# A change to a kernel

A Trainium2 kernel in raw Bass. Each change is traced through the code before it is run; then its result is given, and at the end why.

## The inputs

From the reference program:

~~~python
D_MODEL = 1024
BATCH = 1
SEQ = 1024
DEPTH = 1
DEC_BATCH = 1
DEC_SEQ = 64
PAST_LEN = 256
CHUNK = 64
HEAD_DIM = 64
QBLOCK = 128
EPS = 1e-6
A_HEADS = 4
B_HEADS = 4
B_KV_HEADS = 2
B_WINDOW = 128
B_PREV_CHUNKS = B_WINDOW // CHUNK
C_HEADS = 4
C_QK_DIM = HEAD_DIM // 2
D_HEADS = 4
D_PREV_CHUNKS = 8
D_BAND = D_PREV_CHUNKS * CHUNK
D_REL_CLIP = 128
T5_BUCKETS = 32
T5_MAX_DIST = 128
T5_HEADS = B_HEADS + C_HEADS
FFN_HIDDEN = -(-8 * D_MODEL // (3 * 256)) * 256
IN_SPLITS = (A_HEADS * HEAD_DIM, A_HEADS * HEAD_DIM, A_HEADS * HEAD_DIM,
             B_HEADS * HEAD_DIM, B_KV_HEADS * HEAD_DIM, B_KV_HEADS * HEAD_DIM,
             C_HEADS * HEAD_DIM, C_HEADS * HEAD_DIM, C_HEADS * HEAD_DIM,
             D_HEADS * HEAD_DIM, D_HEADS * HEAD_DIM, D_HEADS * HEAD_DIM)
IN_WIDTH = sum(IN_SPLITS)
MIX_WIDTH = (A_HEADS + B_HEADS + C_HEADS + D_HEADS) * HEAD_DIM
kernel_name = 'hybrid_stream_encoder_step'
F32 = jnp.float32
_drawn_inputs = setup_inputs
def setup_inputs(seed: int = 0) -> dict:
    key = jax.random.key(seed)
    ks = jax.random.split(key, 20)
    nrm = jax.random.normal
    lb = min(B_WINDOW, PAST_LEN)
    ld = min(D_BAND, PAST_LEN)
    return {
        'x_prompt': nrm(ks[0], (BATCH, SEQ, D_MODEL), F32),
        'x_sample': nrm(ks[1], (DEC_BATCH, DEC_SEQ, D_MODEL), F32),
        'cache_a_kv': nrm(ks[2], (DEPTH, DEC_BATCH, PAST_LEN, 2, A_HEADS, HEAD_DIM), F32),
        'cache_b_kv': nrm(ks[3], (DEPTH, DEC_BATCH, lb, 2, B_KV_HEADS, HEAD_DIM), F32),
        'cache_c_kv': nrm(ks[4], (DEPTH, DEC_BATCH, PAST_LEN, 2, C_HEADS, HEAD_DIM), F32),
        'cache_d_kv': nrm(ks[5], (DEPTH, DEC_BATCH, ld, 2, D_HEADS, HEAD_DIM), F32),
        'norm_attn_g': 1.0 + 0.02 * nrm(ks[6], (DEPTH, D_MODEL), F32),
        'w_in': nrm(ks[7], (DEPTH, D_MODEL, IN_WIDTH), F32) * D_MODEL ** -0.5,
        'w_out': nrm(ks[8], (DEPTH, MIX_WIDTH, D_MODEL), F32) * MIX_WIDTH ** -0.5,
        'b_sinks': 0.5 * nrm(ks[9], (DEPTH, B_HEADS), F32),
        'c_lambda': 0.1 * nrm(ks[10], (DEPTH, 4, C_QK_DIM), F32),
        'c_subln_g': 1.0 + 0.02 * nrm(ks[11], (DEPTH, HEAD_DIM), F32),
        'd_rel_bias': 0.1 * nrm(ks[12], (DEPTH, 2 * D_REL_CLIP + 1, D_HEADS), F32),
        't5_bias': 0.1 * nrm(ks[13], (T5_BUCKETS, T5_HEADS), F32),
        'norm_ffn_g': 1.0 + 0.02 * nrm(ks[14], (DEPTH, D_MODEL), F32),
        'w_gate': nrm(ks[15], (DEPTH, D_MODEL, FFN_HIDDEN), F32) * D_MODEL ** -0.5,
        'w_up': nrm(ks[16], (DEPTH, D_MODEL, FFN_HIDDEN), F32) * D_MODEL ** -0.5,
        'w_down': nrm(ks[17], (DEPTH, FFN_HIDDEN, D_MODEL), F32) * FFN_HIDDEN ** -0.5,
        'final_norm_g': 1.0 + 0.02 * nrm(ks[18], (D_MODEL,), F32),
    }
def setup_inputs(seed=0):
    import zlib
    import numpy as np
    out = dict(_drawn_inputs(seed))
    spreads = {}
    factors = {'norm_attn_g': 2.732,
     'b_sinks': 64.0,
     'c_lambda': 5.618,
     'c_subln_g': 6.926,
     'd_rel_bias': 8.0,
     'norm_ffn_g': 4.244,
     'final_norm_g': 8.433,
     'cache_a_kv': 2.687}
    for name, (base, spread) in spreads.items():
        noise = np.random.default_rng([zlib.crc32(name.encode()), seed]).standard_normal(out[name].shape)
        drawn = base * np.exp(spread * noise) if base else spread * noise
        out[name] = __import__('jax').numpy.asarray(drawn.astype(out[name].dtype))
    for name, factor in factors.items():
        out[name] = (out[name] * factor).astype(out[name].dtype)
    return out
~~~

## The kernel

This version passes the check below. Parts that the changes do not touch are left out, as marked.

~~~python
from contextlib import ExitStack
import numpy as np
import concourse.bass as bass
from concourse import mybir
F32 = mybir.dt.float32
F32R = mybir.dt.float32r
ALU = mybir.AluOpType
ACT = mybir.ActivationFunctionType
AX = mybir.AxisListType.X
P = 128
D_MODEL = 1024
SEQ = 1024
DEC = 64
PAST = 256
ROWS = SEQ + DEC
NT = 9
ND = D_MODEL // P
IN_WIDTH = 2816
NIN = IN_WIDTH // P
FFN = 2816
NF = FFN // P
CHUNKS = [(0, 384), (384, 384), (768, 320)]
EPS = 1e-6
NEG = -1e30
LAM_INIT = 0.2
STRIP = 384
QT = {"A": 0, "B": 6, "C": 10, "D": 16}
KTILE = {"A": 2, "B": 8, "C": 12, "D": 18}
K_TILES = [2, 3, 8, 12, 13, 18, 19]
V_TILES = [4, 5, 9, 14, 15, 20, 21]
KC = {"A": 0, "B": 2, "C": 3, "D": 5}
ROW_OFF = {"A": 0, "B": 256, "C": 384, "D": 640}
KV_W = 896
O_TILES = [0, 1, 6, 7, 10, 11, 16, 17]
REACH = {"A": 99, "B": 1, "C": 99, "D": 4}
SAMPLE = 8
# ... lines 37 to 40 left out
        self.n, self.mixer, self.i, self.head, self.part = n, mixer, i, head, part
        self.rows = rows_of(i)
        own = PAST // P if i == SAMPLE else i
        self.first = max(0, own - REACH[mixer])
        self.past = own - self.first
        self.last_w = self.rows
        self.width = self.past * P + self.last_w
        self.blocks = self.past + 1
        self.q_col = i * P
        self.q_tile = QT[mixer] + head // 2
# ... lines 51 to 54 left out
        kv = head // 2 if mixer == "B" else head
        self.v_col = ROW_OFF[mixer] + 64 * kv
    def key_width(self, b):
        return P if b < self.past else self.last_w
def plan_jobs():
    jobs, units = [], []
    for mixer in "ABCD":
        for i in range(NT):
            for head in range(4):
                unit = []
# ... lines 65 to 69 left out
def build(nc, x_prompt, x_sample, cache_a, cache_b, cache_c, cache_d, norm_attn_g, w_in, w_out,
          b_sinks, c_lambda, c_subln_g, d_rel_bias, t5_bias, norm_ffn_g, w_gate, w_up, w_down,
          final_norm_g, bias_select, strips_dram,
          y_prompt, y_sample, a_kv_p, b_kv_p, c_kv_p, d_kv_p, a_kv_s, b_kv_s, c_kv_s, d_kv_s):
    jobs, units = plan_jobs()
    NJ, NU = len(jobs), len(units)
# ... lines 76 to 87 stand in the diff
        u = unit_at(r)
        return u if u is not None and units[u][0].head == 3 else None
    T_LAG, PV_LAG, NORM_LAG, OT_LAG = 2, 3, 4, 5
    for r in range(rounds):
# ... lines 92 to 102 stand in the diff
        def sb(name, shape, dt=F32, to=None):
            return (to or ctx).enter_context(nc.sbuf_tensor(name, shape, dt))
        acc = ctx.enter_context(nc.psum_tensor("acc", [P, 8 * 512], F32))
        def bank(b, width=512, rows=P, at=0):
            return acc[0:rows, b * 512 + at:b * 512 + at + width]
# ... lines 108 to 110 left out
        evac_scale = sb("evac_scale", [P, NIN])
# ... lines 112 to 114 left out
        rstd = sb("rstd", [P, 3 * NT])
        sinks = sb("sinks", [P, 4])
        lam = sb("lam", [P, 8])
# ... lines 118 to 124 stand in the diff
        xhi = sb("xhi", [P, ND, ROWS], F32R, x_split)
        xlo = sb("xlo", [P, ND, ROWS], F32R, x_split)
        x_split.close()
        r1 = ExitStack()
        v_rows = sb("v_rows", [P, NT, KV_W], F32, r1)
        v_cache = sb("v_cache", [P, 2, KV_W], F32, r1)
# ... lines 131 to 146 stand in the diff
        gu_stack.close()
# ... lines 148 to 163 stand in the diff
        win_lo = sb("win_lo", [P, 2, ND, P], F32R, p1)
        p1.close()
        p2 = ExitStack()
        k_cache = sb("k_cache", [P, 2, KV_W], F32, p2)
# ... lines 168 to 184 stand in the diff
        dn_lo = sb("dn_lo", [P, 2, D_MODEL], F32R)
# ... lines 186 to 198 stand in the diff
        consts_ready = sem("consts_ready")
        sq_done = sem("sq_done")
# ... lines 201 to 216 left out
        strip_copied = sem("strip_copied")
        strips_out = sem("strips_out")
        hankel_in = sem("hankel_in")
        prep_ready = sem("prep_ready")
        prep_act = sem("prep_act")
        prep_dve = sem("prep_dve")
        flip_ready = sem("flip_ready")
        swap_in = sem("swap_in")
        krow_out = [sem(f"krow_out{s}") for s in range(2)]
        vrow_out = sem("vrow_out")
        cache_moved = sem("cache_moved")
        bias_ready = sem("bias_ready")
        lam_step = sem("lam_step")
        lam_exp = sem("lam_exp")
        scores_ready = sem("scores_ready")
        vec_step = sem("vec_step")
        max_ready = sem("max_ready")
        exp_done = sem("exp_done")
        keep_masked = sem("keep_masked")
        keep_scanned = sem("keep_scanned")
# ... lines 237 to 250 stand in the diff
        wo_split = sem("wo_split")
        x1_loaded = [sem(f"x1_loaded{j}") for j in range(NT)]
# ... lines 253 to 260 left out
        xhi2_ready = sem("xhi2_ready")
        xlo2_ready = sem("xlo2_ready")
        raw_loaded = [sem(f"raw_loaded{s}") for s in range(6)]
        gu_hi_ready = sem("gu_hi_ready")
        gu_split = sem("gu_split")
# ... lines 266 to 285 left out
        wout_v = w_out.rearrange("l (d p) e -> p (l d) e", p=P)
# ... lines 287 to 295 left out
        width = {"A": 256, "B": 128, "C": 256, "D": 256}
# ... lines 297 to 303 left out
        N_KROW = [sum(kv_target(m, j) is not None for m in "ABCD") for j in range(NT)]
# ... lines 305 to 307 left out
        prep = []
        n_eng = {"act": 0, "dve": 0}
# ... lines 310 to 316 left out
        for b, lo, hi in ((0, 0, 2), (0, 3, 7), (1, 0, 4), (1, 4, 7)):
            add_prep("c", (b, lo, hi), "act")
        for pair in range(6):
            add_prep("f", pair, "dve")
# ... lines 321 to 340 stand in the diff
        def slot_free(eng, n):
            if n >= 4:
                eng.wait_ge(batch_ready, last_batch_of_unit[unit_of[n - 4]] + 1)
        @block.sync
        def _(sp):
# ... lines 346 to 354 left out
            sp.dma_start(sinks[:], bass.AP(b_sinks.tensor, 0, [[0, P], [1, 4]])).then_inc(consts_in, 16)
# ... lines 356 to 394 left out
            for j in range(NT):
                n = rows_of(j)
                sp.wait_ge(prep_act, 2 * (j + 1))
                sp.wait_ge(prep_dve, 2 * (j + 1))
                for m in "ABCD":
                    to = kv_target(m, j)
                    if to is not None:
                        at = ROW_OFF[m]
                        sp.dma_start(to[:, 0], k_rows[0:n, j % 2, at:at + width[m]]).then_inc(krow_out[j % 2], 16)
                        sp.dma_start(to[:, 1], v_rows[0:n, j, at:at + width[m]]).then_inc(vrow_out, 16)
            sp.wait_ge(prep_act, n_eng["act"])
# ... lines 406 to 416 stand in the diff
            def load_ffn(i, s):
                if s < 4:
                    src = (wg_v, wu_v)[s % 2][:, :, bass.ds((i * 2 + s // 2) * P, P)]
                    dst = ffn_raw[:, s].rearrange("p (d n) -> p d n", n=P)
                else:
                    src = wd_v[bass.ds((i * 2 + (s - 4)) * P, P), :]
                    dst = ffn_raw[:, s]
                sp.dma_start(dst, src).then_inc(raw_loaded[s], 16)
# ... lines 425 to 448 left out
        def _(pe):
            def split_product(out, a_hi, a_lo, b_hi, b_lo, first, last):
                pe.matmul(out, a_hi, b_hi, start=first, stop=False)
                pe.matmul(out, a_hi, b_lo, start=False, stop=False)
                return pe.matmul(out, a_lo, b_hi, start=False, stop=last)
# ... lines 454 to 497 left out
            for n, (kind, info, _, _) in enumerate(prep):
# ... lines 499 to 505 left out
                elif kind == "c":
                    b, lo, hi = info
                    pe.wait_ge(cache_in, 16 * 2 * N_CACHE_K)
                    for t, k in enumerate(range(lo, hi)):
                        mm = pe.transpose(bank(n % 4, P, at=t * P), k_cache[:, b, k * P:(k + 1) * P], ident[:])
                else:
                    pe.wait_ge(hankel_in, 48)
                    pe.wait_ge(flip_ready, 2)
                    mm = pe.matmul(bank(n % 4), flip, hankel[:, 2 * info:2 * info + 2], start=True, stop=True)
                mm.then_inc(prep_ready, 1)
            for n in range(len(prep) - 4, len(prep)):
                wait_prep(pe, n)
            pe.wait_ge(strip_copied, 3)
# ... lines 519 to 550 stand in the diff
                                          prob_slot[job.n % 4][0:job.rows, t * P:t * P + w],
                                          ident[0:job.rows, 0:job.rows])
                    mm.then_inc(batch_ready, 1)
            def values(u):
# ... lines 555 to 577 stand in the diff
                                      ident[0:job.rows, 0:job.rows])
                mm.then_inc(batch_ready, 1)
            for r in range(rounds):
                if r < NJ:
                    scores(jobs[r])
                if unit_at(r - T_LAG) is not None:
                    turn_probs(unit_at(r - T_LAG))
                if unit_at(r - PV_LAG) is not None:
                    values(unit_at(r - PV_LAG))
# ... lines 587 to 594 stand in the diff
                for half in range(2):
                    t = 2 * j + half
# ... lines 597 to 605 stand in the diff
            turn2(NT - 1)
            def ffn(i, first, last):
                for k in range(2):
                    pe.wait_ge(gu_split, i * 4 + (2 * k + 2))
                    for c, (at, n) in enumerate(CHUNKS):
# ... lines 611 to 622 left out
                        mm.then_inc(gu_ready, 1)
                pe.wait_ge(dn_split, i * 2 + 2)
                for j in range(NT):
                    n = rows_of(j)
                    pe.wait_ge(h_ready, i * 6 + (4 + j // 3))
                    for half in range(2):
# ... lines 629 to 633 left out
                        for k in range(2):
                            rows, cols = slice(j * P, j * P + n), slice(512 * half, 512 * half + 512)
                            mm = split_product(bank(4 + m % 4, 512, n), h_hi[:, k, rows], h_lo[:, k, rows],
                                               dn_hi[:, k, cols], dn_lo[:, k, cols], k == 0, k == 1)
                        mm.then_inc(down_ready, 1)
# ... lines 639 to 676 stand in the diff
                n = rows_of(j)
                act.activation(junk[0:n], src[0:n], ACT.Square, accum_out=sumsq[0:n, col:col + 1])\
                    .then_inc(done, 1)
            def high_part(t, src, dst, ready, done):
# ... lines 681 to 684 left out
                act.copy(dst[:, 4 * half:4 * half + 4, j * P:j * P + n],
                         src.rearrange("p (q n) -> p q n", n=P)[:, :, 0:n]).then_inc(done, 1)
# ... lines 687 to 705 left out
            for n, (kind, info, engine, _) in enumerate(prep):
# ... lines 707 to 709 left out
                if kind == "k":
                    j, at, tiles = info
                    if j >= 2 and at == 0:
                        act.wait_ge(krow_out[j % 2], 16 * sum(N_KROW[j % 2:j:2]))
# ... lines 714 to 716 left out
                else:
                    b, lo, hi = info
                    act.copy(kT_cache[:, lo:hi, b * P:(b + 1) * P],
                             bank(n % 4, P * (hi - lo)).rearrange("p (k n) -> p k n", n=P)).then_inc(prep_act, 1)
            def probabilities(job):
                slot_free(act, job.n)
                w, n = job.width, job.rows
                src = acc[0:n, 2 * (job.n % 2) * 512:2 * (job.n % 2) * 512 + w]
# ... lines 725 to 755 stand in the diff
                    if j >= 2:
                        act.wait_ge(xt2_ready, 2 * (j - 1))
                    square(j, x1[:, j], xs2[:, j % 2], NT + j, sq2_done)
# ... lines 759 to 761 left out
            def ffn(i, first, last):
                for q in range(6):
                    at, n = CHUNKS[q % 3]
# ... lines 765 to 767 left out
                    act.activation(silu[:, q % 2, 0:n], bank(2 * (q % 2), n), ACT.Silu).then_inc(silu_done, 1)
# ... lines 769 to 782 left out
        def _(dve):
            steps = [0]
            def step(ins):
                steps[0] += 1
                ins.then_inc(vec_step, 1)
                dve.wait_ge(vec_step, steps[0])
            def scale_rows(j, src, dst, ready, col, done):
                n = rows_of(j)
                dve.wait_ge(ready, j + 1)
                dve.tensor_scalar(dst[0:n], src[0:n], rstd[0:n, col:col + 1], None, ALU.mult).then_inc(done, 1)
            def gain(t, base, gains, dst, ready, hi_ready, lo_ready, done):
# ... lines 794 to 797 left out
                src = bank(base + t % 4).rearrange("p (q n) -> p q n", n=P)[:, :, 0:n]
                g = gains[:, 4 * half:4 * half + 4].rearrange("p (q o) -> p q o", o=1).to_broadcast([P, 4, n])
                dve.tensor_tensor(dst.rearrange("p (q n) -> p q n", n=P)[:, :, 0:n], src, g, ALU.mult)\
                    .then_inc(done, 1)
            def split_raw(raw, hi, lo, hi_sem, hi_count, done):
                dve.tensor_copy(hi, raw).then_inc(hi_sem, 1)
                dve.wait_ge(hi_sem, hi_count)
# ... lines 805 to 812 stand in the diff
                dve.wait_ge(win_loaded[s], (u - s) * 8 + 16)
                if not first:
# ... lines 815 to 824 left out
            with dve.Fori(1, NIN // 2) as i:
                for s in range(2):
                    split_win(i * 2 + s, s, False)
# ... lines 828 to 837 stand in the diff
                a, b = lam_in[:, 64 * k:64 * k + 32], lam_in[:, 64 * k + 32:64 * k + 64]
                step(dve.tensor_tensor(a, a, b, ALU.mult))
                dve.tensor_reduce(lam[:, k:k + 1], a, AX, ALU.add).then_inc(lam_step, 1)
            for n, (kind, info, engine, _) in enumerate(prep):
                if engine != "dve":
                    continue
                dve.wait_ge(prep_ready, n + 1)
                if kind == "v":
                    j, at, tiles = info
                    w = P * len(tiles)
                    dve.tensor_copy(v_rows[0:rows_of(j), j, at * P:at * P + w], bank(n % 4, w, rows_of(j)))\
                        .then_inc(prep_dve, 1)
                else:
# ... lines 851 to 864 stand in the diff
                base = 2 * (job.n % 2) * 512
# ... lines 866 to 882 stand in the diff
                if job.n >= 2:
                    dve.wait_ge(weights_ready, job.n - 1)
# ... lines 885 to 888 left out
            def combine(u):
                a, b = units[u]
                n = a.rows
                dve.wait_ge(exp_done, b.n + 1)
# ... lines 893 to 897 left out
                dve.scalar_tensor_tensor(e0, e1, row_inv[0:n, b.n:b.n + 1], e0, ALU.mult, ALU.add)\
                    .then_inc(combined, 1)
            def output(u):
                job = units[u][0]
                n = job.rows
# ... lines 903 to 909 stand in the diff
                    return
                if job.mixer in "BD":
                    step(dve.reciprocal(row_inv[0:n, job.n:job.n + 1], row_sum[0:n, job.n:job.n + 1]))
                dve.wait_ge(pv_done, u + 1)
                inv = row_inv[0:n, job.n:job.n + 1]
                if job.mixer in "BD":
                    dve.tensor_scalar(dst, src, inv, None, ALU.mult).then_inc(out_done, 1)
                    return
                step(dve.tensor_scalar(dst, src, inv, None, ALU.mult))
                if u - first_c >= 1:
                    dve.wait_ge(cvar_pow, u - first_c)
                dve.scalar_tensor_tensor(sq_small(n), dst, 1.0, dst, ALU.mult, ALU.mult,
                                         accum_out=c_var[0:n, 1:2]).then_inc(cvar_sum, 1)
                dve.wait_ge(cvar_pow, u - first_c + 1)
# ... lines 924 to 931 stand in the diff
                    scan(jobs[r - 1])
# ... lines 933 to 939 stand in the diff
                for e in range(ND):
                    dve.wait_ge(o_hi_ready, ND * c + e + 1)
                    dve.tensor_tensor(olo[:, e, at:at + n], hT[:, O_TILES[e], at:at + n],
# ... lines 943 to 949 stand in the diff
                    n = rows_of(j)
                    dve.wait_ge(x1_loaded[j], 16)
                    for half in range(2):
# ... lines 953 to 955 left out
                        dve.tensor_tensor(part, bank(t % 4, 512, n), part, ALU.add).then_inc(x1_added, 1)
# ... lines 957 to 1087 left out
    cols = np.arange(STRIP - 1)
# ... lines 1089 to 1113 left out
    for i, shape in enumerate(_OUTS):
# ... lines 1115 to 1118 left out
~~~

## The check

Each version is built for the chip and then run in the instruction-level simulator with its race detector on. The run must end, and the outputs must be finite and agree with the reference within bounds. A version can fail by a data race, a semaphore race, a deadlock, NaN or inf, wrong values, a read of memory that it has not written, or a refusal by the build. The simulator fills memory that was never written with NaN and refuses most reads of bytes that still belong to an earlier tile.

## Change 1, to the kernel above

~~~diff
--- before.py
+++ after.py
@@ -76,12 +76,7 @@
     unit_of = {job.n: u for u, unit in enumerate(units) for job in unit}
     ends = {unit[-1].n: u for u, unit in enumerate(units)}
     batches = {}
-    copied = {"dve": 0, "act": 0}
     rounds = NJ + 6
-    def add_batch(key, mixer):
-        engine = "dve" if mixer == "A" else "act"
-        batches[key] = (len(batches), engine, copied[engine])
-        copied[engine] += 1
     def unit_at(r):
         return ends.get(r)
     def block_at(r):
@@ -92,11 +87,14 @@
         u = unit_at(r - T_LAG)
         if u is not None:
             for b in range(-(-units[u][0].blocks // 4)):
-                add_batch(("p", u, b), units[u][0].mixer)
+                batches[("p", u, b)] = len(batches)
         u = block_at(r - OT_LAG)
         if u is not None:
-            add_batch(("o", u), units[u][0].mixer)
-    by_number = {v[0]: v for v in batches.values()}
+            batches[("o", u)] = len(batches)
+    first_job = {m: next(j.n for j in jobs if j.mixer == m) for m in "ABCD"}
+    first_unit = {m: unit_of[first_job[m]] for m in "ABCD"}
+    p_batches = [n for key, n in sorted(batches.items(), key=lambda kv: kv[1]) if key[0] == "p"]
+    p_index = {n: i for i, n in enumerate(p_batches)}
     with ExitStack() as ctx:
         def sem(name):
             return ctx.enter_context(nc.semaphore(name))
@@ -118,7 +116,7 @@
         c_var = sb("c_var", [P, 12])
         lam_in = sb("lam_in", [P, 128])
         subln = sb("subln", [P, 64])
-        neg_max = sb("neg_max", [P, NJ])
+        low_z = sb("low_z", [P, NJ])
         row_sum = sb("row_sum", [P, NJ])
         row_inv = sb("row_inv", [P, NJ])
         x_split = ExitStack()
@@ -131,16 +129,23 @@
         kT_cache = sb("kT_cache", [P, 7, PAST], F32, r1)
         bias = sb("bias", [P, 12, 2 * P], F32, r1)
         kT_swap = sb("kT_swap", [P, ROWS + P], F32, r1)
+        probs_x = sb("probs_x", [P, D_MODEL], F32, r1)
         r1.close()
+        r1r = ExitStack()
+        v_rows_r = sb("v_rows_r", [P, NT, KV_W], F32R, r1r)
+        v_cache_r = sb("v_cache_r", [P, 2, KV_W], F32R, r1r)
+        kT_cache_r = sb("kT_cache_r", [P, 7, PAST], F32R, r1r)
+        sb("over_bias", [P, 12, 2 * P], F32, r1r)
+        kT_swap_r = sb("kT_swap_r", [P, ROWS + P], F32R, r1r)
+        r1r.close()
         ohi = sb("ohi", [P, ND, ROWS], F32R)
         olo = sb("olo", [P, ND, ROWS], F32R)
         r2 = ExitStack()
         hT = sb("hT", [P, NIN, ROWS], F32, r2)
         r2.close()
-        x1 = sb("x1", [P, NT, D_MODEL], F32)
-        wo_stack = ExitStack()
-        wo_hi = sb("wo_hi", [P, ND, D_MODEL], F32R, wo_stack)
-        wo_stack.close()
+        r2r = ExitStack()
+        hT_r = sb("hT_r", [P, NIN, ROWS], F32R, r2r)
+        r2r.close()
         gu_stack = ExitStack()
         gu_hi = sb("gu_hi", [P, 4, ND, P], F32R, gu_stack)
         gu_lo = sb("gu_lo", [P, 4, ND, P], F32R, gu_stack)
@@ -148,16 +153,13 @@
         y_out = sb("y_out", [P, 2, D_MODEL], F32)
         gain_fin = sb("gain_fin", [P, D_MODEL], F32)
         sq_junk = sb("sq_junk", [P, D_MODEL], F32)
-        pad2 = sb("pad2", [P, 4096], F32)
-        norm2 = ExitStack()
-        xs2 = sb("xs2", [P, 2, D_MODEL], F32, norm2)
-        xg2 = sb("xg2", [P, 2, 512], F32, norm2)
-        norm2.close()
+        sb("behind_gain", [P, 4096], F32)
         h_hi = sb("h_hi", [P, 2, ROWS], F32R)
         h_lo = sb("h_lo", [P, 2, ROWS], F32R)
         silu = sb("silu", [P, 2, 384], F32)
         prod = sb("prod", [P, 2, 384], F32)
-        pad3 = sb("pad3", [P, 640], F32)
+        sb("before_x1", [P, 640], F32)
+        x1 = sb("x1", [P, NT, D_MODEL], F32)
         p1 = ExitStack()
         win_raw = sb("win_raw", [P, 2, ND, P], F32, p1)
         win_hi = sb("win_hi", [P, 2, ND, P], F32R, p1)
@@ -168,17 +170,17 @@
         k_rows = sb("k_rows", [P, 2, KV_W], F32, p2)
         select = sb("select", [P, 4, STRIP], F32, p2)
         hankel = sb("hankel", [P, 12, 2 * P], F32, p2)
+        prep_room = sb("prep_room", [P, 1312], F32, p2)
         p2.close()
         p3 = ExitStack()
-        wo_raw = sb("wo_raw", [P, ND, D_MODEL], F32, p3)
+        q_hi = sb("q_hi", [P, 2, ROWS], F32R, p3)
+        k_hi = sb("k_hi", [P, 2, ROWS + PAST], F32R, p3)
+        v_hi = sb("v_hi", [P, NT + 2, 256], F32R, p3)
+        o_rows = sb("o_rows", [P, 2, 256], F32, p3)
+        probs_e = sb("probs_e", [P, 2, D_MODEL], F32, p3)
         p3.close()
-        p3b = ExitStack()
-        wo_lo = sb("wo_lo", [P, ND, D_MODEL], F32R, p3b)
-        p3b.close()
         p4 = ExitStack()
-        sb("behind", [P, 8192], F32, p4)
-        probs_e = sb("probs_e", [P, 2, D_MODEL], F32, p4)
-        o_rows = sb("o_rows", [P, 2, 256], F32, p4)
+        wo_hi = sb("wo_hi", [P, ND, D_MODEL], F32R, p4)
         p4.close()
         ffn_raw = sb("ffn_raw", [P, 6, D_MODEL], F32)
         dn_hi = sb("dn_hi", [P, 2, D_MODEL], F32R)
@@ -186,13 +188,20 @@
         x_in = [hT[:, 19 + s, 0:D_MODEL] for s in range(3)]
         xs1 = [hT[:, 17 + s, 0:D_MODEL] for s in range(2)]
         xg1 = [hT[:, 16, 512 * s:512 * s + 512] for s in range(2)]
-        prep_space = probs_e[:].rearrange("p a b -> p (a b)")
+        prep_space = prep_room[:]
         strips = prep_space[0:4, 0:3 * STRIP].rearrange("h (g n) -> h g n", g=3)
         flip = prep_space[:, 1152:1152 + P]
         table = prep_space[:, 1280:1312].rearrange("p (c h) -> p c h", c=4)
-        prob_slot = [hT[:, 20, 0:D_MODEL], hT[:, 21, 0:D_MODEL], probs_e[:, 0, :], probs_e[:, 1, :]]
+        prob_slot = [hT[:, 9, 0:D_MODEL], probs_x[:], probs_e[:, 0, :], probs_e[:, 1, :]]
         keep_scan = [hT[:, 4, 0:D_MODEL + 1], hT[:, 5, 0:D_MODEL + 1]]
-        probs_t = [hT[:, 14 + s, 0:D_MODEL].rearrange("p (b q) -> p b q", q=P) for s in range(2)]
+        pt_hi = [hT_r[:, 14 + s, 0:D_MODEL].rearrange("p (b q) -> p b q", q=P) for s in range(2)]
+        pt_lo = [hT_r[:, 20 + s, 0:D_MODEL].rearrange("p (b q) -> p b q", q=P) for s in range(2)]
+        WO_TILE = [2, 3, 4, 5, 8, 12, 10, 11]
+        EARLY_WO = 6
+        wo_raw = [hT[:, t, 0:D_MODEL] for t in WO_TILE]
+        wo_lo = [hT_r[:, t, 0:D_MODEL] for t in WO_TILE]
+        xs2 = hT[:, 0:2, 0:D_MODEL]
+        xg2 = hT[:, 6, 0:D_MODEL].rearrange("p (s n) -> p s n", s=2)
         consts_in = sem("consts_in")
         x_loaded = [sem(f"x_loaded{s}") for s in range(3)]
         ident_ready = sem("ident_ready")
@@ -237,14 +246,18 @@
         weights_ready = sem("weights_ready")
         combined = sem("combined")
         batch_ready = sem("batch_ready")
-        copied_dve = sem("copied_dve")
-        copied_act = sem("copied_act")
+        pt_hi_ready = sem("pt_hi_ready")
+        batch_copied = sem("batch_copied")
+        qk_hi_ready = sem("qk_hi_ready")
+        qk_split = sem("qk_split")
+        v_hi_ready = sem("v_hi_ready")
+        v_split = sem("v_split")
         pv_done = sem("pv_done")
         out_done = sem("out_done")
         cvar_sum = sem("cvar_sum")
         cvar_mean = sem("cvar_mean")
         cvar_pow = sem("cvar_pow")
-        wo_loaded = sem("wo_loaded")
+        wo_loaded = [sem(f"wo_loaded{e}") for e in range(ND)]
         o_hi_ready = sem("o_hi_ready")
         o_split = sem("o_split")
         wo_hi_ready = sem("wo_hi_ready")
@@ -321,20 +334,36 @@
         def wait_prep(eng, n):
             _, _, engine, index = prep[n]
             eng.wait_ge(prep_act if engine == "act" else prep_dve, index + 1)
-        def wait_batch(eng, n):
-            _, engine, index = by_number[n]
-            eng.wait_ge(copied_act if engine == "act" else copied_dve, index + 1)
+        def qk_parts(m):
+            t, k, c = QT[m], KTILE[m], KC[m]
+            parts = [(hT[:, t + i], q_hi[:, i], hT_r[:, t + i]) for i in range(2)]
+            if m == "B":
+                parts += [(hT[:, k], k_hi[:, 0, 0:ROWS], hT_r[:, k]),
+                          (kT_swap[:], k_hi[:, 1, 0:ROWS + P], kT_swap_r[:]),
+                          (kT_cache[:, c, P:PAST], k_hi[:, 0, ROWS:ROWS + P], kT_cache_r[:, c, P:PAST])]
+            else:
+                parts += [(hT[:, k + i], k_hi[:, i, 0:ROWS], hT_r[:, k + i]) for i in range(2)]
+                parts += [(kT_cache[:, c:c + 2], k_hi[:, :, ROWS:ROWS + PAST], kT_cache_r[:, c:c + 2])]
+            return parts
+        def v_parts(m):
+            w, at = width[m], ROW_OFF[m]
+            old = slice(1, 2) if m == "B" else slice(0, 2)
+            return [(v_rows[:, 0:NT - 1, at:at + w], v_hi[:, 0:NT - 1, 0:w], v_rows_r[:, 0:NT - 1, at:at + w]),
+                    (v_rows[0:DEC, NT - 1, at:at + w], v_hi[0:DEC, NT - 1, 0:w], v_rows_r[0:DEC, NT - 1, at:at + w]),
+                    (v_cache[:, old, at:at + w], v_hi[:, NT + old.start:NT + 2, 0:w], v_cache_r[:, old, at:at + w])]
+        QK_PARTS, V_PARTS = 5, 3
+        V_ROUND = 2
         def wait_weights(eng, u):
             mixer = units[u][0].mixer
             if mixer == "A":
                 eng.wait_ge(weights_ready, u + 1)
             elif mixer == "C":
-                eng.wait_ge(combined, u + 1 - first_c)
+                eng.wait_ge(combined, u + 1 - first_unit["C"])
             else:
                 eng.wait_ge(exp_done, units[u][-1].n + 1)
-        first_c = next(u for u, unit in enumerate(units) if unit[0].mixer == "C")
+        first_c = first_unit["C"]
         last_batch_of_unit = {}
-        for key, (n, _, _) in batches.items():
+        for key, n in batches.items():
             if key[0] == "p":
                 last_batch_of_unit[key[1]] = max(last_batch_of_unit.get(key[1], 0), n)
         a_jobs = sum(job.mixer == "A" for job in jobs)
@@ -406,11 +435,14 @@
             for a, b in ((0, 64), (64, 0)):
                 sp.dma_start(kT_swap[a:a + 64, ROWS:ROWS + P], kT_cache[b:b + 64, KC["B"], P:2 * P])\
                     .then_inc(swap_in, 16)
-            for s in range(2):
-                sp.wait_ge(krow_out[s], 16 * sum(N_KROW[s::2]))
-            sp.wait_ge(prep_ready, len(prep))
-            for e in range(ND):
-                sp.dma_start(wo_raw[:, e], wout_v[:, e]).then_inc(wo_loaded, 16)
+            sp.wait_ge(exp_done, first_job["D"])
+            sp.wait_ge(batch_ready, last_batch_of_unit[first_unit["D"] - 1] + 1)
+            sp.wait_ge(out_done, first_unit["D"])
+            for e in range(EARLY_WO):
+                sp.dma_start(wo_raw[e], wout_v[:, e]).then_inc(wo_loaded[e], 16)
+            sp.wait_ge(o_split, 3 * ND)
+            for e in range(EARLY_WO, ND):
+                sp.dma_start(wo_raw[e], wout_v[:, e]).then_inc(wo_loaded[e], 16)
             sp.wait_ge(o_split, 3 * ND)
             for j in range(NT):
                 sp.dma_start(x1[0:rows_of(j), j], x_dram(j)).then_inc(x1_loaded[j], 16)
@@ -519,32 +551,39 @@
             def keys(job):
                 p = slice(job.p0, job.p0 + job.dim)
                 m, tile = job.mixer, job.head // 2
-                swapped = m == "B" and job.head // 2 != job.head % 2
                 if m == "B":
-                    tile = 0
-                new = kT_swap[p, 0:ROWS] if swapped else hT[p, KTILE[m] + tile, :]
+                    tile = int(job.head // 2 != job.head % 2)
+                    low = kT_swap_r[p, 0:ROWS] if tile else hT_r[p, KTILE[m], :]
+                    old = kT_swap_r[p, ROWS:ROWS + P] if tile else kT_cache_r[p, KC[m], P:PAST]
+                    old_hi = k_hi[p, tile, ROWS:ROWS + P]
+                else:
+                    low = hT_r[p, KTILE[m] + tile, :]
+                    old, old_hi = kT_cache_r[p, KC[m] + tile, :], k_hi[p, tile, ROWS:ROWS + PAST]
+                high = k_hi[p, tile, 0:ROWS]
                 if job.i != SAMPLE:
                     a, w = job.first * P, job.width
-                    return [(c, new[:, a + c:a + min(c + 512, w)]) for c in range(0, w, 512)]
-                old = kT_swap[p, ROWS - P:ROWS + P] if swapped else kT_cache[p, KC[m] + tile, :]
-                return [(0, old[:, job.first * P:PAST]), (job.past * P, new[:, SEQ:ROWS])]
+                    cuts = [(c, a + c, a + min(c + 512, w)) for c in range(0, w, 512)]
+                    return [(c, high[:, x:y], low[:, x:y]) for c, x, y in cuts]
+                return [(0, old_hi, old), (job.past * P, high[:, SEQ:ROWS], low[:, SEQ:ROWS])]
             def scores(job):
                 if job.n >= 2:
                     pe.wait_ge(exp_done, job.n - 1)
-                if job.mixer == "B":
-                    pe.wait_ge(swap_in, 64)
+                if job.n == first_job[job.mixer]:
+                    pe.wait_ge(qk_split, QK_PARTS * ("ABCD".index(job.mixer) + 1))
                 base = 2 * (job.n % 2) * 512
-                q = hT[job.p0:job.p0 + job.dim, job.q_tile, job.q_col:job.q_col + job.rows]
-                for c, k in keys(job):
-                    mm = pe.matmul(acc[0:job.rows, base + c:base + c + k.shape[1]], q, k, start=True, stop=True)
+                p, cols = slice(job.p0, job.p0 + job.dim), slice(job.q_col, job.q_col + job.rows)
+                high, low = q_hi[p, job.head // 2, cols], hT_r[p, job.q_tile, cols]
+                for c, k, k_low in keys(job):
+                    mm = split_product(acc[0:job.rows, base + c:base + c + k.shape[1]], high, low, k, k_low,
+                                       True, True)
                 mm.then_inc(scores_ready, 1)
             def turn_probs(u):
                 job = units[u][0]
                 wait_weights(pe, u)
                 for b in range(-(-job.blocks // 4)):
-                    n, _, _ = batches[("p", u, b)]
+                    n = batches[("p", u, b)]
                     if n >= 2:
-                        wait_batch(pe, n - 2)
+                        pe.wait_ge(batch_copied, n - 1)
                     for t in range(4 * b, min(4 * b + 4, job.blocks)):
                         w = job.key_width(t)
                         mm = pe.transpose(bank(4 + n % 2, job.rows, w, (t % 4) * P),
@@ -555,23 +594,28 @@
                 job = units[u][0]
                 if u >= 2:
                     pe.wait_ge(out_done, u - 1)
+                if u == first_unit[job.mixer]:
+                    pe.wait_ge(v_split, V_PARTS * ("ABCD".index(job.mixer) + 1))
+                v = slice(job.v_col, job.v_col + 64)
+                v_h = slice(job.v_col - ROW_OFF[job.mixer], job.v_col - ROW_OFF[job.mixer] + 64)
                 for t in range(job.blocks):
                     w = job.key_width(t)
                     if t % 4 == 0:
-                        wait_batch(pe, batches[("p", u, t // 4)][0])
-                    v = slice(job.v_col, job.v_col + 64)
+                        pe.wait_ge(batch_copied, batches[("p", u, t // 4)] + 1)
                     if job.i != SAMPLE:
-                        rows = v_rows[:, job.first + t, v]
+                        high, low = v_hi[:, job.first + t, v_h], v_rows_r[:, job.first + t, v]
+                    elif t < job.past:
+                        high, low = v_hi[:, NT + job.first + t, v_h], v_cache_r[:, job.first + t, v]
                     else:
-                        rows = v_cache[:, job.first + t, v] if t < job.past else v_rows[0:w, NT - 1, v]
-                    mm = pe.matmul(bank(6 + u % 2, 64, job.rows), probs_t[u % 2][0:w, t, 0:job.rows], rows,
-                                   start=t == 0, stop=t == job.blocks - 1)
+                        high, low = v_hi[0:w, NT - 1, v_h], v_rows_r[0:w, NT - 1, v]
+                    mm = split_product(bank(6 + u % 2, 64, job.rows), pt_hi[u % 2][0:w, t, 0:job.rows],
+                                       pt_lo[u % 2][0:w, t, 0:job.rows], high, low, t == 0, t == job.blocks - 1)
                 mm.then_inc(pv_done, 1)
             def turn_out(u):
                 job = units[u][0]
-                n, _, _ = batches[("o", u)]
+                n = batches[("o", u)]
                 pe.wait_ge(out_done, u + 1)
-                wait_batch(pe, n - 2)
+                pe.wait_ge(batch_copied, n - 1)
                 for t in range(2):
                     mm = pe.transpose(bank(4 + n % 2, job.rows, at=t * P),
                                       o_rows[0:job.rows, (u // 4) % 2, t * P:(t + 1) * P],
@@ -587,8 +631,6 @@
                 if block_at(r - OT_LAG) is not None:
                     turn_out(block_at(r - OT_LAG))
             turn2 = turn_x(lambda j: xs2[:, j % 2], xs2_ready, xg2_ready, xt2_ready, 4)
-            pe.wait_ge(copied_act, copied["act"])
-            pe.wait_ge(wo_split, ND)
             for j in range(NT):
                 n = rows_of(j)
                 pe.wait_ge(o_split, ND * (j // 3 + 1))
@@ -597,9 +639,11 @@
                     if t >= 4:
                         pe.wait_ge(x1_added, t - 3)
                     for e in range(ND):
+                        if t == 0:
+                            pe.wait_ge(wo_split, e + 1)
                         rows, cols = slice(j * P, j * P + n), slice(512 * half, 512 * half + 512)
                         mm = split_product(bank(t % 4, 512, n), ohi[:, e, rows], olo[:, e, rows],
-                                           wo_hi[:, e, cols], wo_lo[:, e, cols], e == 0, e == ND - 1)
+                                           wo_hi[:, e, cols], wo_lo[e][:, cols], e == 0, e == ND - 1)
                     mm.then_inc(mix_ready, 1)
                 if j:
                     turn2(j - 1)
@@ -639,38 +683,14 @@
             ffn(0, True, False)
             with pe.Fori(1, NF // 2) as i:
                 ffn(i, False, False)
-        def copy_batches(eng, name, r):
-            copy = nc.scalar.copy if name == "act" else nc.vector.tensor_copy
-            done = copied_act if name == "act" else copied_dve
-            u = unit_at(r - T_LAG)
-            if u is not None:
-                job = units[u][0]
-                for b in range(-(-job.blocks // 4)):
-                    n, engine, _ = batches[("p", u, b)]
-                    if engine != name:
-                        continue
-                    eng.wait_ge(batch_ready, n + 1)
-                    if b == 0 and u >= 2:
-                        eng.wait_ge(pv_done, u - 1)
-                    lo, hi = 4 * b, min(4 * b + 4, job.blocks)
-                    src = bank(4 + n % 2).rearrange("p (t q) -> p t q", q=P)
-                    dst = probs_t[u % 2]
-                    if job.i == SAMPLE:
-                        if job.past:
-                            copy(dst[:, lo:hi - 1, 0:job.rows], src[:, 0:hi - 1 - lo, 0:job.rows])
-                        ins = copy(dst[0:DEC, hi - 1, 0:job.rows], src[0:DEC, hi - 1 - lo, 0:job.rows])
-                    else:
-                        ins = copy(dst[:, lo:hi], src[:, 0:hi - lo])
-                    ins.then_inc(done, 1)
-            u = block_at(r - OT_LAG)
-            if u is not None:
-                n, engine, _ = batches[("o", u)]
-                if engine == name:
-                    job = units[u][0]
-                    eng.wait_ge(batch_ready, n + 1)
-                    src = bank(4 + n % 2, 2 * P).rearrange("p (t q) -> p t q", q=P)[:, :, 0:job.rows]
-                    copy(hT[:, QT[job.mixer]:QT[job.mixer] + 2, job.q_col:job.q_col + job.rows], src)\
-                        .then_inc(done, 1)
+        def batch_parts(u, b):
+            job, n = units[u][0], batches[("p", u, b)]
+            lo, hi = 4 * b, min(4 * b + 4, job.blocks)
+            src = bank(4 + n % 2).rearrange("p (t q) -> p t q", q=P)
+            if job.i != SAMPLE:
+                return [(src[:, 0:hi - lo], (slice(None), slice(lo, hi)))]
+            parts = [(src[:, 0:hi - 1 - lo, 0:DEC], (slice(None), slice(lo, hi - 1), slice(0, DEC)))]
+            return parts + [(src[0:DEC, hi - 1 - lo, 0:DEC], (slice(0, DEC), hi - 1, slice(0, DEC)))]
         @block.scalar
         def _(act):
             def square(j, src, junk, col, done):
@@ -725,31 +745,55 @@
                 dst = prob_slot[job.n % 4][0:n, 0:w]
                 if job.mixer == "A":
                     act.wait_ge(scores_ready, job.n + 1)
-                    act.activation(dst, src, ACT.Sigmoid, scale=-1.0).then_inc(exp_done, 1)
+                    act.activation(dst, src, ACT.Sigmoid).then_inc(exp_done, 1)
                 else:
                     if job.mixer == "B":
                         w += 1
                         src = acc[0:n, 2 * (job.n % 2) * 512:2 * (job.n % 2) * 512 + w]
                         dst = prob_slot[job.n % 4][0:n, 0:w]
                     act.wait_ge(max_ready, job.n + 1 - a_jobs)
-                    act.activation(dst, src, ACT.Exp, bias=neg_max[0:n, job.n:job.n + 1],
+                    act.activation(dst, src, ACT.Exp, scale=-1.0, bias=low_z[0:n, job.n:job.n + 1],
                                    accum_out=row_sum[0:n, job.n:job.n + 1]).then_inc(exp_done, 1)
+            def high_qk(m):
+                for i, (src, high, _) in enumerate(qk_parts(m)):
+                    act.copy(high, src).then_inc(qk_hi_ready, 1)
+            def high_v(m):
+                act.wait_ge(pv_done, first_unit[m])
+                for src, high, _ in v_parts(m):
+                    act.copy(high, src).then_inc(v_hi_ready, 1)
+            act.wait_ge(prep_dve, n_eng["dve"])
+            for slot in range(2):
+                act.wait_ge(krow_out[slot], 16 * sum(N_KROW[slot::2]))
+            act.wait_ge(vrow_out, 16 * sum(N_KROW))
+            act.wait_ge(swap_in, 64)
             for r in range(rounds):
+                for m in "ABCD":
+                    if r == first_job[m]:
+                        act.wait_ge(scores_ready, r)
+                        high_qk(m)
+                    if r == first_job[m] + V_ROUND + 1:
+                        high_v(m)
                 if r < NJ and jobs[r].mixer == "A":
                     probabilities(jobs[r])
                 if 1 <= r <= NJ and jobs[r - 1].mixer != "A":
                     probabilities(jobs[r - 1])
-                copy_batches(act, "act", r)
+                u = unit_at(r - T_LAG)
+                if u is not None:
+                    for b in range(-(-units[u][0].blocks // 4)):
+                        act.wait_ge(batch_ready, batches[("p", u, b)] + 1)
+                        if b == 0 and u >= 2:
+                            act.wait_ge(pv_done, u - 1)
+                        for src, to in batch_parts(u, b):
+                            ins = act.copy(pt_hi[u % 2][to], src)
+                        ins.then_inc(pt_hi_ready, 1)
             act.wait_ge(pv_done, NU)
-            act.wait_ge(copied_act, copied["act"])
-            act.wait_ge(vrow_out, 16 * sum(N_KROW))
+            act.wait_ge(batch_copied, len(batches))
             for c, (at, n) in enumerate(CHUNKS):
                 for e in range(ND):
                     act.copy(ohi[:, e, at:at + n], hT[:, O_TILES[e], at:at + n]).then_inc(o_hi_ready, 1)
-            act.wait_ge(o_split, 3 * ND)
-            act.wait_ge(wo_loaded, 16 * ND)
             for e in range(ND):
-                act.copy(wo_hi[:, e], wo_raw[:, e]).then_inc(wo_hi_ready, 1)
+                act.wait_ge(wo_loaded[e], 16)
+                act.copy(wo_hi[:, e], wo_raw[e]).then_inc(wo_hi_ready, 1)
             for j in range(NT + 1):
                 if j < NT:
                     act.wait_ge(x1_added, 2 * j + 2)
@@ -805,8 +849,8 @@
                 dve.tensor_tensor(lo, raw, hi.bitcast(F32), ALU.subtract).then_inc(done, 1)
             dve.memset(evac_scale[:], 1.0).then_inc(consts_ready, 1)
             dve.wait_ge(consts_ready, 1)
-            for m, s in (("A", 64 ** -0.5), ("B", 64 ** -0.5), ("C", 32 ** -0.5), ("D", 64 ** -0.5)):
-                ins = dve.memset(evac_scale[:, QT[m]:QT[m] + 2], s)
+            for m, s in (("A", 64), ("B", 64), ("C", 32), ("D", 64)):
+                ins = dve.memset(evac_scale[:, QT[m]:QT[m] + 2], -s ** -0.5)
             ins.then_inc(consts_ready, 1)
             dve.wait_ge(consts_in, 80)
             def split_win(u, s, first):
@@ -828,10 +872,10 @@
             for g in range(3):
                 dve.wait_ge(strip_ready, g + 1)
                 if g == 0:
-                    dve.tensor_copy(strips[:, g], bank(4, STRIP, 4)).then_inc(strip_copied, 1)
+                    dve.tensor_scalar(strips[:, g], bank(4, STRIP, 4), -1.0, None, ALU.mult).then_inc(strip_copied, 1)
                 else:
                     step(dve.tensor_copy(c_var[0:4, 0:1], bank(4 + g, 1, 4)))
-                    dve.tensor_scalar(strips[:, g], bank(4 + g, STRIP, 4), c_var[0:4, 0:1], None, ALU.subtract)\
+                    dve.tensor_scalar(strips[:, g], bank(4 + g, STRIP, 4), c_var[0:4, 0:1], -1.0, ALU.subtract, ALU.mult)\
                         .then_inc(strip_copied, 1)
                     dve.wait_ge(strip_copied, g + 1)
             for k in range(2):
@@ -851,14 +895,15 @@
                     dve.tensor_copy(bias[:, 2 * info:2 * info + 2], bank(n % 4).rearrange("p (h n) -> p h n", n=2 * P))\
                         .then_inc(prep_dve, 1)
             dve.wait_ge(prep_dve, n_eng["dve"])
-            dve.memset(bias[0:64, :, P + 64:2 * P], NEG).then_inc(bias_ready, 1)
-            dve.memset(bias[64:P, 0:4, 0:64], NEG).then_inc(bias_ready, 1)
+            dve.memset(bias[0:64, :, P + 64:2 * P], -NEG).then_inc(bias_ready, 1)
+            dve.memset(bias[64:P, 0:4, 0:64], -NEG).then_inc(bias_ready, 1)
             for s in range(2):
                 step(dve.memset(keep_scan[s][:, D_MODEL:D_MODEL + 1], 1.0))
             dve.wait_ge(lam_exp, 1)
             step(dve.tensor_tensor(lam[:, 4:5], lam[:, 3:4], lam[:, 2:3], ALU.subtract))
             step(dve.tensor_scalar(lam[:, 5:6], lam[:, 4:5], LAM_INIT, None, ALU.subtract))
             step(dve.tensor_scalar(subln[:], subln[:], 1.0 - LAM_INIT, None, ALU.mult))
+            step(dve.tensor_scalar(sinks[:], sinks[:], -1.0, None, ALU.mult))
             dve.wait_ge(bias_ready, 2)
             def maximum(job):
                 n, w = job.rows, job.width
@@ -866,17 +911,19 @@
                 dve.wait_ge(scores_ready, job.n + 1)
                 near = min(w, P + job.last_w)
                 head = 4 * "BCD".index(job.mixer) + job.head
+                start = 3e38
+                if job.mixer == "B":
+                    start = sinks[0:n, job.head:job.head + 1]
+                    dve.tensor_copy(acc[0:n, base + w:base + w + 1], start)
+                if job.mixer == "D" and job.past == 4:
+                    step(dve.memset(acc[64:P, base:base + 64], -NEG))
+                if w > near:
+                    start = low_z[0:n, job.n:job.n + 1]
+                    step(dve.tensor_reduce(start, acc[0:n, base:base + w - near], AX, ALU.min))
                 s = acc[0:n, base + w - near:base + w]
                 b0 = P + job.last_w - near
-                ins = dve.tensor_tensor(s, s, bias[0:n, head, b0:b0 + near], ALU.add)
-                if job.mixer == "B":
-                    ins = dve.tensor_copy(acc[0:n, base + w:base + w + 1], sinks[0:n, job.head:job.head + 1])
-                    w += 1
-                if job.mixer == "D" and job.past == 4:
-                    ins = dve.memset(acc[64:P, base:base + 64], NEG)
-                step(ins)
-                dve.tensor_reduce(neg_max[0:n, job.n:job.n + 1], acc[0:n, base:base + w], AX, ALU.max, negate=True)\
-                    .then_inc(max_ready, 1)
+                dve.tensor_tensor_reduce(s, s, bias[0:n, head, b0:b0 + near], 1.0, start, ALU.add, ALU.min,
+                                         low_z[0:n, job.n:job.n + 1]).then_inc(max_ready, 1)
             def scan(job):
                 n, w = job.rows, job.width
                 dve.wait_ge(keep_masked, job.n + 1)
@@ -903,7 +950,7 @@
                 dst = o_rows[0:n, (u // 4) % 2, 64 * job.head:64 * job.head + 64]
                 src = bank(6 + u % 2, 64, n)
                 if job.head == 0 and u >= 8:
-                    dve.wait_ge(batch_ready, batches[("o", u - 5)][0] + 1)
+                    dve.wait_ge(batch_ready, batches[("o", u - 5)] + 1)
                 if job.mixer == "A":
                     dve.wait_ge(pv_done, u + 1)
                     dve.tensor_copy(dst, src).then_inc(out_done, 1)
@@ -924,8 +971,21 @@
                 dve.scalar_tensor_tensor(dst, dst, c_var[0:n, 3:4], subln[0:n], ALU.mult, ALU.mult)\
                     .then_inc(out_done, 1)
             def sq_small(n):
-                return hT[0:n, 4, 0:64]
+                return hT[0:n, 9, D_MODEL:D_MODEL + 64]
+            def low_qk(m):
+                for i, (src, high, low) in enumerate(qk_parts(m)):
+                    dve.wait_ge(qk_hi_ready, QK_PARTS * "ABCD".index(m) + i + 1)
+                    dve.tensor_tensor(low, src, high.bitcast(F32), ALU.subtract).then_inc(qk_split, 1)
+            def low_v(m):
+                for i, (src, high, low) in enumerate(v_parts(m)):
+                    dve.wait_ge(v_hi_ready, V_PARTS * "ABCD".index(m) + i + 1)
+                    dve.tensor_tensor(low, src, high.bitcast(F32), ALU.subtract).then_inc(v_split, 1)
             for r in range(rounds):
+                for m in "ABCD":
+                    if r == first_job[m]:
+                        low_qk(m)
+                    if r == first_job[m] + V_ROUND + 1:
+                        low_v(m)
                 if r < NJ and jobs[r].mixer != "A":
                     maximum(jobs[r])
                 if 1 <= r <= NJ and jobs[r - 1].mixer == "A":
@@ -933,7 +993,20 @@
                 u = unit_at(r - 2)
                 if u is not None and units[u][0].mixer == "C":
                     combine(u)
-                copy_batches(dve, "dve", r)
+                u = unit_at(r - T_LAG)
+                if u is not None:
+                    for b in range(-(-units[u][0].blocks // 4)):
+                        dve.wait_ge(pt_hi_ready, p_index[batches[("p", u, b)]] + 1)
+                        for src, to in batch_parts(u, b):
+                            ins = dve.tensor_tensor(pt_lo[u % 2][to], src, pt_hi[u % 2][to].bitcast(F32), ALU.subtract)
+                        ins.then_inc(batch_copied, 1)
+                u = block_at(r - OT_LAG)
+                if u is not None:
+                    job, n = units[u][0], batches[("o", u)]
+                    dve.wait_ge(batch_ready, n + 1)
+                    src = bank(4 + n % 2, 2 * P).rearrange("p (t q) -> p t q", q=P)[:, :, 0:job.rows]
+                    dve.tensor_copy(hT[:, QT[job.mixer]:QT[job.mixer] + 2, job.q_col:job.q_col + job.rows], src)\
+                        .then_inc(batch_copied, 1)
                 if unit_at(r - NORM_LAG) is not None:
                     output(unit_at(r - NORM_LAG))
             for c, (at, n) in enumerate(CHUNKS):
@@ -943,7 +1016,7 @@
                                       ohi[:, e, at:at + n].bitcast(F32), ALU.subtract).then_inc(o_split, 1)
             for e in range(ND):
                 dve.wait_ge(wo_hi_ready, e + 1)
-                dve.tensor_tensor(wo_lo[:, e], wo_raw[:, e], wo_hi[:, e].bitcast(F32), ALU.subtract)\
+                dve.tensor_tensor(wo_lo[e], wo_raw[e], wo_hi[:, e].bitcast(F32), ALU.subtract)\
                     .then_inc(wo_split, 1)
             for j in range(NT + 1):
                 if j < NT:
~~~

### Trace

1. Hunks in order.
   - Batch numbering loses its per-engine counts and gains `first_job`, `first_unit`, `p_index`.
   - `neg_max` becomes `low_z`.
   - `probs_x` joins `r1`. Float32r aliases `v_rows_r`, `v_cache_r`, `kT_cache_r`, `kT_swap_r` and `hT_r` appear.
   - `x1` moves to the end of the `hT` span, and `wo_raw`/`wo_lo`/`xs2`/`xg2` move into `hT` tiles.
   - `p3` holds `q_hi`, `k_hi`, `v_hi`, `o_rows`, `probs_e`; `p4` holds `wo_hi`.
   - New semaphores: `pt_hi_ready`, `batch_copied`, `qk_*`, `v_*`, and a list `wo_loaded`.
   - SP loads `wo` in two groups.
   - PE scores and values become three-term split products.
   - ACT makes high parts and DVE low parts.
   - Score signs flip: `evac_scale`, strips, masks, sinks, Exp scale, min instead of max.

2. Aliases in the first region. `r1`: 32256 + 7168 + 7168 + 12288 + 4864 + 4096 = 67840 bytes, inside `ohi`+`olo` = 69632. `r1r` repeats the first five in order, `over_bias` holding the place of `bias`, so each `_r` name lies on its partner.

3. `hT` span, 22 × 4352 = 95744. From its base: `gu_hi`/`gu_lo` 0–32768; `y_out` to `behind_gain` also 0–32768; `h_hi`, `h_lo` to 50176; `silu`, `prod` to 56320; `before_x1` to 58880; `x1` to 95744. The end matches exactly. The highest `WO_TILE` is 12, ending at 56576, below `x1`.

4. `p` region. `p2` = 7168 + 7168 + 6144 + 12288 + 5248 = 38016; `p3` = 8704 + 10752 + 11264 + 2048 + 8192 = 40960, equal to `ffn_raw`+`dn_hi`+`dn_lo`. The old `p4` reached 43008, so space does not grow.

5. Does `q_hi` overwrite live preparation data? ACT first waits `prep_dve` at its total, all `krow_out`, all `vrow_out` and `swap_in` 64. `k_rows` readers are the row DMAs. `hankel`, `flip` and `k_cache` are read by PE preparation work, whose results DVE or ACT has copied. The strips were consumed before `hankel_in`. Closed by those waits.

6. ACT wrote `kT_cache` itself and `high_qk` reads it. The swap DMAs that read `kT_cache` stand behind `sp.wait_ge(prep_act, n_eng["act"])`, and ACT waits for `swap_in`, so the writes completed.

7. `qk_parts` counts. A: 2 + 2 + 1 = 5. B: 2 + 3 = 5. The thresholds are 5, 10, 15, 20. B sample has first=1, past=1: `k_hi[p, tile, ROWS:ROWS+P]` is filled from cache columns 128–255 for tile 0, and by the whole `kT_swap` for tile 1. Key widths are 128 and 64, and `past * P` = 128 matches.

8. Could switching mixers overwrite `q_hi` still in use? At r = `first_job[m]` ACT waits `scores_ready` r, so every earlier score matmul is complete. PE then waits `qk_split`. A cycle? ACT round r-1 needs PE round r-1 batches, which need weights of older jobs. DVE round r begins with `low_qk`, after finishing round r-1. No edge points back to PE scores of round r.

9. Values. Unit 0 is valued at round 3; `high_v("A")` runs at round 0+2+1 = 3 on `pv_done` ≥ 0. For B the previous unit is valued at first+2 and `high_v` runs at first+3, when PE wants it. For C the first unit ends at first+1 and is valued at first+4. `V_PARTS` is 3 per mixer, thresholds 3 to 12. The short last row tile is handled by a `0:DEC` part. The DMA readers of `v_rows` ended at `vrow_out`.

10. Batches. Numbers are assigned p then o within a round; PE makes them in that order and DVE increments `batch_copied` in that order. PE batch n waits `batch_copied` ≥ n-1, so batch n-2 left bank 4 + n%2. ACT reads the bank first, and DVE waits `pt_hi_ready` at `p_index`+1 before reading it, so the two never share a bank. `pt_hi[u%2]` waits `pv_done` u-1; `pt_lo` inherits that order through `pt_hi_ready`.

11. Sample scores put two groups in one bank with `start=True`. The Trainium skill's PSUM page says a first matmul clears written bits, not data. The first group's three matmuls are already issued and the second uses other columns, so the sums stand.

12. Signs. `-s ** -0.5` is -(s^-0.5), so z = -score. A: Sigmoid(z) equals the former Sigmoid(-score). Others: exp(-z + min z) equals exp(score - max). Strips, masks and sinks are negated. With masked z near +1e30 the exponential is 0.

13. `maximum` by hand. C, i=0: w=128, near=128, b0=128, start 3e38. C, i=7: near=256, the far 768 columns are reduced into `low_z` with a `step`, and the result seeds the fused reduction. D with past 4 steps its memset before reducing columns 0–383. B's sink column w lies outside the fused range and is included through `start`. One PSUM tensor and one SBUF tensor enter, so the one-PSUM-input rule holds. The printed lines do not show the signature of `tensor_tensor_reduce`; the argument order reads sensibly. `max_ready` sits on the later DVE instruction, and ACT follows it.

14. Slots. Tile 9 is B's value tile, dead after preparation; it holds `prob_slot[0]` in columns 0–1023, and `sq_small` takes 1024–1087. Tiles 14, 15, 20 and 21 are value tiles too. Keep scans stay in tiles 4 and 5.

15. Early `wo` loads fill tiles 2, 3, 4, 5, 8, 12. SP waits `exp_done` at the first D job, the last C batch and C's `out_done`, so the A, B and C keys and the keep scans are finished. Tiles 10 and 11 are C outputs and wait for `o_split` 24. Does that stall `o_split`? ACT's `ohi` copies need only `pv_done` and `batch_copied`, so no cycle.

16. `wo_hi` overlays `q_hi` to `o_rows`. ACT writes it after `pv_done` NU and all batches copied, so PE has finished with them. PE waits `wo_split` e+1 at t=0; `wo_split` follows all 24 `o_split` increments on DVE, which covers the removed `copied_act` wait, and `xs2` in tiles 0–1.

17. Later overlays: `gu_hi`/`gu_lo` now cover `xs2`, `xg2` and some `wo_lo`. They earlier covered `wo_hi`, and `ffn_raw` covered `wo_lo`, so the mix lifetime was already respected. DVE makes the gate/up split after its normalisation loop; the exact FFN waits are left out.

18. Forecast. No certain fault was found. The riskiest new accesses are the in-place low parts over `kT_cache` and `v_rows`, closed by `swap_in`, `vrow_out` and the `*_hi_ready` chains. What remains is the unseen FFN entry and the fused reduction's operand form. The version should pass.

Verdict before the run: it passes the check (chance of passing: 73 in 100).

### Result

The version failed with a data race.

~~~text
RaceCondition: Single-core race (core 0)
WRITE(gu_lo) without proper synchronization with prior op READ(hT) which is Pool instruction #225, but this WRITE is only synchronized with Pool instructions through #224.
Prior Instruction I-11167 :  PL TensorTensor wait:S[xhi2_ready]>=17 out=[dt.float32r@olo_set+1024:[[8704, 128], [1088, 4], [1, 64]]] in=[dt.float32@hT_set+6528:[[23936, 128], [128, 4], [1, 64]], dt.float32@ohi_set+1024:[[8704, 128], [1088, 4], [1, 64]]] op=AluOpType.subtract  update:S[xlo2_ready]++1
Current Instruction I-10215 : DVE TensorTensor wait:S[gu_hi_ready]>=3 out=[dt.float32r@gu_lo_set+2048:[[4096, 128], [1, 1024]]] in=[dt.float32@ffn_raw_set+2048:[[6144, 128], [1, 1024]], dt.float32@gu_hi_set+2048:[[4096, 128], [1, 1024]]] op=AluOpType.subtract  update:S[gu_split]++1
~~~

## Trying a fix

The Pool line reads `hT` at element 6528 = 6 x 1088, so slot 0 of `xg2`, which `xg2 = hT[:, 6, 0:D_MODEL]` put at bytes 26112 to 28160. The DVE line writes `gu_lo` from element 2048, bytes 24576 to 28672 of the same span. Waiting for `xhi2_ready` 17, the read is piece 16 of 18. The gains likely wait only for the slot's previous use, so piece 17 proves piece 15, Pool #224; pieces 16 and 17 stay open. Before the change `xg2` lay over `h_hi` and `h_lo`, which need the first FFN products. A repair needs a wait for all 18 low parts or a place outside `gu_hi`/`gu_lo`. No printed DVE line lies between the last gain and the splits. Tile 9, bytes 39168 to 43264, is outside and no `WO_TILE`. `xs2` overlays `gu_hi` too, but its readers are transposes that the gains follow.

~~~diff
--- before.py
+++ after.py
@@ -202,5 +202,5 @@
         wo_lo = [hT_r[:, t, 0:D_MODEL] for t in WO_TILE]
         xs2 = hT[:, 0:2, 0:D_MODEL]
-        xg2 = hT[:, 6, 0:D_MODEL].rearrange("p (s n) -> p s n", s=2)
+        xg2 = hT[:, 9, 0:D_MODEL].rearrange("p (s n) -> p s n", s=2)
         consts_in = sem("consts_in")
         x_loaded = [sem(f"x_loaded{s}") for s in range(3)]
~~~

Tile 9 ends below `x1` and clear of `gu_lo`; its last users, `prob_slot[0]` and `sq_small`, are finished before the second normalisation. It meets `h_hi[:, 1]` from column 512 and `h_lo[:, 0]` up to column 447, written only after FFN products that need the second norm's parts. The old place crossed the same two rows. The unseen per-chunk waits, and a later fault hidden behind this one, are the remaining risk. No space or count changes. Chance of passing: 85 in 100.

The patched version passed the check.

The run confirms that moving `xg2` to tile 9 ends the reported race with every wait kept; the patched version was not run on a chip. It cures the fault and gives up no part of the change. That the gains follow the transposes, and that `h_hi` and `h_lo` come after the needed products, are guesses at left-out lines. That the gains wait for the slot's previous use rests on a left-out line too, though it fits the Pool #224 in the message. A DVE wait for `xlo2_ready` 18 before the first split should serve too.

## Why change 1 failed

The rule is that a buffer's bytes may be written by a later stage only when that writer is ordered after the last reads on every engine. A wait made before refilling a slot proves the reads only up to the slot's previous use. Before the change, `pad2` held `xs2` and `xg2` behind the 32768 bytes of `gu`, so the splits never reached them.

A chip could give wrong values too: the Trainium skill's architecture page calls unsynchronised concurrent access a real hazard. The failing version was not run on one.

The trace in hindsight. Step 17 went wrong. It saw that "`gu_hi`/`gu_lo` now cover `xs2`, `xg2` and some `wo_lo`", then closed on "the mix lifetime was already respected". That lifetime covers `wo_hi` and `wo_lo`, which PE reads. It says nothing of `xg2`, whose readers make `xhi2` and `xlo2` after each row tile's mix, the last of them after the whole mix. DVE's order after its own loop was taken to cover another engine's reads.

The printed code showed the danger. The new tile 6 starts at 26112, inside `gu_lo`. The separate `lo_ready` parameter of `gain` and the semaphore `xlo2_ready` show that the low part has its own completion. The printed body of `split_raw` waits only for `hi_sem`. The right question was who waits for the last two `xlo2_ready` increments before `gu_lo` is written.

Step 16 did not ask it either: its closing line covers the writes into tiles 0 and 1, not the last reads of `xg2`. Step 18 named the unseen FFN entry as a risk, but it called other accesses the riskiest and forecast a pass, which the run refuted. The byte sums of steps 2 to 4 recount correctly. The patched version keeps them all and moves `xg2` alone.

To carry over. When a buffer moves onto bytes that a later stage reuses, list that buffer's own last readers on every engine and find the wait by which the later writer learns of the final reads; a slot-reuse wait two trips back does not cover them.
